# A change to a kernel

A Trainium2 kernel in raw Bass. Each change is traced through the code before it is run; then its result is given, and at the end why.

## The inputs

From the reference program:

~~~python
D_MODEL = 1024
BATCH = 1
SEQ = 256
DEPTH = 1
PLE_DIM = 256
EPS = 1e-6
LRU_WIDTH = 1024
LRU_BLOCKS = 8
LRU_BLOCK = LRU_WIDTH // LRU_BLOCKS
LRU_CONV = 4
LRU_C = 8.0
N_HEADS = 8
HEAD_DIM = 128
N_KV_HEADS = 2
GROUP = N_HEADS // N_KV_HEADS
ATTN_WIDTH = N_HEADS * HEAD_DIM
KV_WIDTH = N_KV_HEADS * HEAD_DIM
IDX_HEADS = 8
IDX_DIM = 64
TOPK_MAX = 256
Q_BLOCK = 128
N_BUCKETS = 32
MAX_DISTANCE = 128
D_FF = 3072
FFN_CONV = 3
IN_SPLITS = (LRU_WIDTH, LRU_WIDTH, ATTN_WIDTH, KV_WIDTH, KV_WIDTH,
             IDX_HEADS * IDX_DIM, IDX_DIM, IDX_HEADS, D_MODEL, D_MODEL)
IN_WIDTH = sum(IN_SPLITS)
CHUNK = 64
LEFT_CHUNKS = 8
BAND = (LEFT_CHUNKS + 1) * CHUNK
NEG = -1e30
A_HEADS = 8
A_HEAD_DIM = 64
A_WIDTH = A_HEADS * A_HEAD_DIM
REL_CLIP = 128
B_HEADS = 4
B_HEAD_DIM = 64
B_V_DIM = 2 * B_HEAD_DIM
B_QK_WIDTH = B_HEADS * 2 * B_HEAD_DIM
B_WIDTH = B_HEADS * B_V_DIM
T5_BUCKETS = 32
T5_MAX_DIST = 128
N_BRANCH = 2
D_FF_2 = 2816
_drawn_inputs = setup_inputs
def setup_inputs(seed=0):
    out = dict(first_inputs(seed))
    for name, value in second_inputs(seed + 1).items():
        if name != "x":
            out[name + "_2"] = value
    return out
def setup_inputs(seed=0):
    import zlib
    import numpy as np
    out = dict(_drawn_inputs(seed))
    spreads = {}
    factors = {'lru_conv_b': 3.221,
     'lru_ba': 64.0,
     'lru_bx': 40.198,
     'q_norm': 7.33,
     'k_norm': 8.0,
     'ffn_conv_b': 8.0,
     'ple_norm': 6.156,
     'ffn1_norm_2': 3.158,
     'b_gate_2': 8.0,
     'rel_bias_a_2': 22.392,
     'lambda_q2_2': 45.432,
     'lambda_k2_2': 200.0,
     'subln_g_2': 3.654,
     'ffn2_norm_2': 3.857,
     'lambda_k1_2': 2.898}
    for name, (base, spread) in spreads.items():
        noise = np.random.default_rng([zlib.crc32(name.encode()), seed]).standard_normal(out[name].shape)
        drawn = base * np.exp(spread * noise) if base else spread * noise
        out[name] = __import__('jax').numpy.asarray(drawn.astype(out[name].dtype))
    for name, factor in factors.items():
        out[name] = (out[name] * factor).astype(out[name].dtype)
    return out
~~~

## The kernel

This version passes the check below. Parts that the changes do not touch are left out, as marked.

~~~python
import math
from contextlib import ExitStack
import numpy as np
import concourse.bass as bass
from concourse import mybir
F32 = mybir.dt.float32
F32R = mybir.dt.float32r
ACT = mybir.ActivationFunctionType
ALU = mybir.AluOpType
AX = mybir.AxisListType.X
P = 128
T = 256
D = 1024
K = D // P
# ... lines 15 to 20 left out
RING = 3
SLOT = 2048
LOADED = 96
REL = 384
UNIT_COUNTS = [("KI", 1), ("QI", 2), ("K", 1), ("V", 1), ("Q", 4), ("LX0", 1), ("LG0", 1), ("LX1", 1), ("LG1", 1),
               ("LX2", 1), ("LG2", 1), ("LX3", 1), ("LG3", 1), ("RI0", 1), ("GA", 4), ("RI1", 1), ("GB", 4),
               ("YB", 4), ("YA", 4), ("WO", 4),
               ("UP1", H1), ("DN1", 24), ("PR", 1), ("PG", 4), ("UP2", H2), ("DN2", 24),
# ... lines 29 to 35 stand in the diff
    U[_name] = len(FIRST_GROUP)
    for _m in range(_n):
        FIRST_GROUP.append(len(LAST_READER))
        UNIT_NAME.append(_name)
        for _ in range(GROUPS.get(_name, 1)):
# ... lines 41 to 46 left out
READ_BY = {e: [0] for e in "AD"}
# ... lines 48 to 66 left out
POOL_LOWS = {0: 5, 2: 3, 4: 5}
LATE_BEFORE = {0: 0, 2: 3, 4: 8}
LO, _at = {}, 0
for _name, _n in [("N0", POOL_LOWS[0]), ("Y0", 2), ("Y1", 2), ("MRG1", 4), ("H1", H1), ("P", 1),
                  ("N2", POOL_LOWS[2]), ("H2", H2), ("N4", POOL_LOWS[4]), ("MRG2", 4), ("H3", H2)]:
    LO[_name] = _at
    _at += _n
HI, _at = {}, 0
# ... lines 75 to 81 stand in the diff
              [("lru_conv_w", 32), ("lru_conv_b", 8), ("lru_lambda", 8), ("q_norm", 1), ("k_norm", 1), ("ffn_norm", 8),
               ("ple_norm", 8), ("ffn1_norm_2", 8), ("mix_norm_2", 8), ("ffn2_norm_2", 8), ("final_norm_2", 8),
# ... lines 84 to 96 left out
for _e, _work in {6: dict(S=6), 8: dict(S=8, T=6), 9: dict(O=6), 10: dict(S=10, T=8), 11: dict(O=8), 12: dict(S=12, T=10),
                  13: dict(O=10), 14: dict(S=14, T=12), 15: dict(O=12), 16: dict(S=16, T=13), 17: dict(O=13),
                  18: dict(T=14), 19: dict(O=14)}.items():
    MIX2[_e] = _work
def tiles_turned(t):
    return (t, t + 1) if t < 12 else (t,)
# ... lines 103 to 109 stand in the diff
NORMS = ["mix_norm", "ffn_norm", "ple_norm", "ffn1_norm_2", "mix_norm_2", "ffn2_norm_2", "final_norm_2"]
def bucket_one_hots():
# ... lines 112 to 121 left out
def build(nc, A, onehots, out):
    with ExitStack() as ctx:
        def sb(name, shape, dt=F32):
            return ctx.enter_context(nc.sbuf_tensor(name, shape, dt))
        def sem(name):
            return ctx.enter_context(nc.semaphore(name))
        raw = sb("raw", [P, RING, SLOT])
        wh = sb("wh", [P, RING, SLOT], F32R)
        wl = sb("wl", [P, RING, SLOT], F32R)
        x = sb("x", [P, K, T])
        parts = sb("parts", [P, H1 + K, 2, T], F32R)
        hx, xx = parts[:, 0:H1, :, :], parts[:, H1:H1 + K, :, :]
        xh, xl = xx[:, :, 0, :], xx[:, :, 1, :]
        hh, hl = hx[:, :, 0, :], hx[:, :, 1, :]
        page_x = sb("page_x", [P, K, T])
        page_g = sb("page_g", [P, K, T])
        page_y = sb("page_y", [P, K, T])
        page_q = sb("page_q", [P, K, T])
        bias8 = sb("bias8", [P, 8, T])
        bias4 = sb("bias4", [P, 4, T])
        vals = sb("vals", [P, 2048])
        logit = sb("logit", [P, 4, 512])
        turned = sb("turned", [P, 2, 512])
        mask = sb("mask", [P, 2, T])
        kt1 = sb("kt1", [P, 512])
        root = sb("root", [P, 512])
        pT = sb("pT", [P, 2, T])
        ident = sb("ident", [P, P])
        ones = sb("ones", [P, T])
        prm = sb("prm", [P, 256])
# ... lines 152 to 157 left out
        nmax = sb("nmax", [P, 4, 4])
        esum = sb("esum", [P, 4, 4])
        eps = sb("eps", [P, 1])
        scrap = sb("scrap", [P, 1])
# ... lines 162 to 167 stand in the diff
        banks = [psum[:, i, :] for i in range(8)]
# ... lines 169 to 175 stand in the diff
        table3 = nc.dram_tensor("table3", (4, REL), F32).ap()
        xtok = page_x[:, :, :].rearrange("p k t -> p (k t)").rearrange("p (i d) -> p i d", i=2)
        conv, gate_b = page_x, page_x
        lgate, prod = page_g, page_g
        squares = page_y
        v1 = vals[:, 0:512]
        qidx = vals[:, 512:1536].rearrange("p (m t) -> p m t", m=4)
        kidx = vals[:, 1536:1792]
        widx = vals[64:72, 1792:2048]
# ... lines 185 to 189 left out
        prow = page_g[:, 0:len(PARAM_ROWS), 0:P]
# ... lines 191 to 200 left out
        def param(name, r=0):
            c = COLUMN[name] + r
            return prm[:, c:c + 1] if isinstance(c, int) else prm[:, bass.ds(c, 1)]
        x_loaded = [sem("x_loaded0"), sem("x_loaded1")]
        gain_loaded, gain_turned, gain_ready = sem("gain_loaded"), sem("gain_turned"), sem("gain_ready")
        p_loaded, prm_loaded, misc_loaded = sem("p_loaded"), sem("prm_loaded"), sem("misc_loaded")
        loaded = [[sem(f"loaded{h}_{i}") for i in range(RING)] for h in range(2)]
        rounded = sem("rounded")
        rest = sem("rest")
        mm_done = sem("mm_done")
        read_a, read_d = sem("read_a"), sem("read_d")
        low_copied, prod_done, main_added = sem("low_copied"), sem("prod_done"), sem("main_added")
        lo_done = sem("lo_done")
# ... lines 214 to 216 left out
        x_turned, x_copied = sem("x_turned"), sem("x_copied")
# ... lines 218 to 223 left out
        sq_done, stat_done, root_done, diag_done, inv_done = (
            sem("sq_done"), sem("stat_done"), sem("root_done"), sem("diag_done"), sem("inv_done"))
        xn_done, xh_done = sem("xn_done"), sem("xh_done")
        hsq, hstat, hroot, hdiag, hinv, hnorm = sem("hsq"), sem("hstat"), sem("hroot"), sem("hdiag"), sem("hinv"), sem("hnorm")
        s_done, relu_done, logit_done, exp_done, prob_done = sem("s_done"), sem("relu_done"), sem("logit_done"), sem("exp_done"), sem("prob_done")
        score_acc, masked, topk_done, mask_done = sem("score_acc"), sem("masked"), sem("topk_done"), sem("mask_done")
# ... lines 230 to 233 left out
        wi_turned, wi_ready, ki_twice = sem("wi_turned"), sem("wi_ready"), sem("ki_twice")
        ob_copied = sem("ob_copied")
# ... lines 236 to 242 stand in the diff
        added = sem("added")
        last_add = sem("last_add")
# ... lines 245 to 250 left out
        def group(u):
            return FIRST_GROUP[u]
# ... lines 253 to 255 left out
        def bank(g):
            g_pr, g_qa = group(U["PR"]), group(U["QA"])
            if g_pr <= g < group(U["UP2"]):
                return banks[(1, 3, 5)[(g - g_pr) % 3]]
            if g_qa <= g < group(U["WO2"]):
                return banks[(1, 2, 0)[(g - g_qa) % 3]]
            return banks[g % 3]
# ... lines 263 to 266 left out
        def low_part(base, n=2):
            return psum[:, base:base + n, T:2 * T]
# ... lines 269 to 275 stand in the diff
        def _(sp):
            xin = A["x"][0].rearrange("(i p) d -> p i d", p=P)
            for h in range(2):
                for i in range(2):
                    sp.dma_start(xtok[:, i, h * 512:(h + 1) * 512], xin[:, i, h * 512:(h + 1) * 512]).then_inc(x_loaded[h], 16)
            def view(name):
                return A[name][0].rearrange("(k p) n -> p k n", p=P)
            def load(u, pieces, i3=0):
                if u >= RING:
                    sp.wait_ge(rest, u - behind(u) + 1 + 3 * i3)
                transfers = pieces(raw[:, u % RING, half(u) * SLOT // 2:])
                for dst, src in transfers:
                    sp.dma_start(dst, src).then_inc(loaded[half(u)][u % RING], LOADED // len(transfers))
            def cols(name, c0, n=256):
                def pieces(slot):
                    k = SLOT // n
                    return [(slot.rearrange("p (k n) -> p k n", k=k), view(name)[:, 0:k, c0:c0 + n])]
                return pieces
# ... lines 294 to 299 stand in the diff
                            a = a.rearrange("l j d -> l (j d)")
                        src = a.rearrange("l (r p) -> (l r) p", p=P) if len(a.shape) == 2 else a.rearrange("(r p) -> r p", p=P)
                        sp.dma_start(prow[r:r + n, t, :], src).then_inc(prm_loaded, 16)
                        r += n
                sp.dma_start(rb32, A["rel_bias"]).then_inc(misc_loaded, 16)
                with nc.allow_non_contiguous_dma(reason="128 elements"):
                    sp.dma_start(t532, A["t5_bias_2"].rearrange("h b -> b h")).then_inc(misc_loaded, 16)
                sp.dma_start(hot, onehots).then_inc(misc_loaded, 16)
                for v, name in enumerate(("lambda_q1_2", "lambda_k1_2", "lambda_q2_2", "lambda_k2_2")):
                    sp.dma_start(lamv[:, v, :], A[name].to_broadcast([P, 64])).then_inc(misc_loaded, 16)
                sp.dma_start(ptok, A["p"][0, 0].rearrange("(i q) d -> q i d", q=P)).then_inc(p_loaded, 16)
                sp.wait_ge(consts, CONSTS)
                sp.dma_start(clip_table[:, 127:383], A["rel_bias_a_2"][0, :, 0:256]).then_inc(clip_loaded, 16)
            def shifted(tab, nh):
                return bass.AP(tab.tensor, tab.offset, [[1, P], [REL, nh], [1, T]])
            w_in = view("w_in")
# ... lines 316 to 318 left out
            for m in range(2):
                load(U["QI"] + m, cols("w_in", 3584 + 256 * m))
            small_loads()
            for name, c0, n in (("K", 3072, 1), ("V", 3328, 1), ("Q", 2048, 4), ("LX0", 0, 1), ("LG0", 1024, 1),
# ... lines 323 to 330 stand in the diff
                    sp.dma_start(table2, clip_table).then_inc(table_out[1], 16)
            def gates(m):
# ... lines 333 to 365 left out
            def load_down(name, w, parts):
                wv = A[w][0].rearrange("(k p) n -> p k n", p=P)
                for c in range(K):
                    k0 = 0
# ... lines 370 to 397 left out
        def backwards(view):
            ap = [list(d) for d in view.ap]
            step, n = ap[-1]
            return bass.AP(view.tensor, view.offset + (P - 1) * step, ap[:-1] + [[P * step, n // P], [-step, P]])
        def by_half(view):
            ap = [list(d) for d in view.ap]
            step, n = ap[-1]
            return bass.AP(view.tensor, view.offset, ap[:-1] + [[P * step, n // P], [step, P]])
# ... lines 406 to 408 left out
        def o_view(t):
            if t < 12:
                i, heads = HEAD_GROUPS[t % 6]
                part = slice(0, P)
# ... lines 413 to 416 left out
            else:
                i, heads = DIFF_TILES[t - 12]
                part, tiles = slice(0, P), slice(4 + heads[0], 4 + heads[-1] + 1)
# ... lines 420 to 425 left out
        def _(act):
            def round_unit(u, i3=0):
                act.wait_ge(loaded[half(u)][u % RING], LOADED * (LOADS[u] + 1) + LOADED * i3)
                if u >= RING:
                    act.wait_ge(mm_done, group(u - behind(u) + 1) + 3 * i3)
                act.activation(place(wh, u), place(raw, u), ACT.Copy).then_inc(rounded, 1)
            def group_done(g, i3=0):
                act.wait_ge(mm_done, g + 1 + 3 * i3)
            def evac(g, dst, src=None, func=ACT.Copy, **kw):
                group_done(g)
                act.activation(dst, bank(g)[:, :] if src is None else src, func, **kw).then_inc(read_a, 1)
            def square_x(event, value, k0, nk):
                act.wait_ge(event, value)
                act.activation(squares[:, k0:k0 + nk, :], x[:, k0:k0 + nk, :], ACT.Square).then_inc(sq_done, 1)
            def preload(func):
                act.activation(scrap[:, :], ones[:, 0:1], func)
            def rms_root(n):
                act.wait_ge(stat_done, n + 1)
                for i in range(2):
                    ins = act.activation(rms[:, i:i + 1], sum_banks[i][:, 0:1], ACT.Sqrt, bias=eps[:, :], scale=1.0 / D)
                ins.then_inc(root_done, 1)
            def copy_inv(n):
                act.wait_ge(inv_done, n + 1)
                act.activation(root[:, T:2 * T], stat_bank[:, 0:T], ACT.Copy).then_inc(inv_copied, 1)
            def norm_high(n):
                for k in range(K):
# ... lines 452 to 478 stand in the diff
            act.activation(table[0:4, 1, :], o_bank[0:4, 0:REL], ACT.Copy).then_inc(tab_sb, 1)
            act.wait_ge(tab_sb, 2)
            act.dma_start(table1, table[:, 0, :]).then_inc(table_out[0], 16)
            act.dma_start(table3, table[0:4, 1, :]).then_inc(table_out[2], 16)
            act.wait_ge(p_turned, 1)
# ... lines 484 to 493 stand in the diff
            act.wait_ge(lam_ready, 1)
            act.activation(lam[:, 2:4], lam[:, 0:2], ACT.Exp).then_inc(act_seq, 1)
            act.wait_ge(act_seq, 1)
            act.activation(cvec[:, 1, :], cvec[:, 0, :], ACT.Ln, bias=1.0).then_inc(act_seq, 1)
            act.wait_ge(act_seq, 3)
            act.activation(cvec[:, 2, :], cvec[:, 1, :], ACT.Copy, scale=-4.0).then_inc(act_seq, 1)
            act.activation(gsub[:, :], param("subln_g_2"), ACT.Copy, scale=-0.8).then_inc(act_seq, 1)
            def qk_raw(n, g, dst):
                group_done(g)
                if n >= 2:
                    act.wait_ge(hstat, n - 1)
                src = backwards(bank(g)[:, :]) if n else by_half(bank(g)[:, :])
                act.activation(by_half(logit[:, 2 + n % 2, :]), src, ACT.Square).then_inc(hsq, 1)
                evac(g, by_half(dst), src)
# ... lines 508 to 520 left out
            def exps(a):
# ... lines 522 to 524 left out
                for n in range(len(heads)):
                    part = logit[:, a % 4, n * w:(n + 1) * w]
# ... lines 527 to 535 left out
            def o_high(t):
                part, tiles, tok, src = o_view(t)
# ... lines 538 to 541 left out
                act.activation(hh[part, tiles, tok], src, ACT.Copy).then_inc(oh_done, 1)
            def first_tap(m):
                g = group(U[f"LX{m}"])
                group_done(g)
                for s in range(2):
                    n = 2 * m + s
                    act.activation(conv[:, n, :], bank(g)[:, s * T:(s + 1) * T], ACT.Identity, bias=param("lru_conv_b", n),
                                   scale=param("lru_conv_w", 24 + n)).then_inc(tap_done, 1)
            def split_conv(m):
                act.wait_ge(read_d, READ_BY["D"][group(U[f"LX{m}"]) + 1])
                act.activation(hh[:, 2 * m:2 * m + 2, :], conv[:, 2 * m:2 * m + 2, :], ACT.Copy).then_inc(conv_high, 1)
# ... lines 553 to 563 stand in the diff
            round_unit(7)
            qk_raw(1, 5, page_q[:, 0:2, :].rearrange("p a t -> p (a t)"))
# ... lines 566 to 600 left out
            def lru_tanhs(b, blocks):
# ... lines 602 to 604 left out
                for n in blocks:
# ... lines 606 to 608 left out
                    act.activation(li[:, n, :], bank(g)[:, T:2 * T], ACT.Tanh, bias=param("lru_bx", 4 * b + n),
                                   scale=0.5).then_inc(read_a, 1)
# ... lines 611 to 742 left out
            def ffn_down(name, n):
                preload(ACT.Sqrt)
                def square(c):
                    xc, slot = x[:, c:c + 1, :], 0 if c == 0 else 3 if c == 7 else 2 - c % 2
                    if 1 <= c < 7:
                        act.wait_ge(added, ADDED[n] + c - 2)
                    act.wait_ge(read_d, READ_BY["D"][group(U[name]) + 3 * c + 3])
                    if n in UNSCALED:
                        act.activation(xh[:, c:c + 1, :], xc, ACT.Copy, scale=param(NORMS[n], c)).then_inc(ux_high, 1)
                    act.activation(squares[:, slot:slot + 1, :], xc, ACT.Square).then_inc(sq_done, 1)
                for r in range(3):
                    round_unit(U[name] + 3 + r)
                for c in range(8):
                    square(c)
                    units = range(U[name] + 3 * c + 6, U[name] + 3 * c + 9) if c < 6 else range(U[name] + 24, U[name] + 26) if c < 7 else ()
                    for u in units:
                        if u < N_UNITS:
                            round_unit(u)
# ... lines 761 to 819 left out
                    for t in tiles_turned(MIX2[e]["T"]):
# ... lines 821 to 831 left out
                    exps(MIX2[e]["S"])
                    exps(MIX2[e]["S"] + 1)
# ... lines 834 to 942 left out
        def _(dve):
# ... lines 944 to 948 left out
            def need(n):
                dve.wait_ge(dve_seq, n)
# ... lines 951 to 958 stand in the diff
                dve.wait_ge(root_done, n + 1)
                need(mark(dve.reciprocal(rms[:, :], rms[:, :])))
                diag = root[:, 0:T].rearrange("p (i t) -> p i t", i=2)
                dve.tensor_tensor(diag, ident[:, :].unsqueeze(1).to_broadcast([P, 2, P]),
                                  rms[:, :].unsqueeze(2).to_broadcast([P, 2, P]), ALU.mult).then_inc(diag_done, 1)
            def norm_tiles(n):
                if n in UNSCALED:
                    dve.wait_ge(inv_copied, UNSCALED[n] + 1)
                    inv = root[:, T:2 * T]
                else:
                    dve.wait_ge(inv_done, n + 1)
                    inv = stat_bank[:, 0:T]
                for k in range(K):
                    dve.scalar_tensor_tensor(out=squares[:, k, :], in0=x[:, k, :], scalar=param(NORMS[n], k),
                                             in1=inv, op0=ALU.mult, op1=ALU.mult).then_inc(xn_done, 1)
                for k in range(POOL_LOWS[n], K):
                    dve.wait_ge(xh_done, HI[f"N{n}"] + k + 1)
                    high, low, t0 = normed(n)
                    dve.tensor_tensor(low[:, t0 + k, :], squares[:, k, :], high[:, t0 + k, :].bitcast(F32), ALU.subtract).then_inc(late_lows, 1)
            def normalize(n):
                norm_diag(n)
                norm_tiles(n)
            def unscaled_low(n, k0, nk):
                high, low, t0 = unscaled(n)
                for k in range(k0, k0 + nk):
                    dve.wait_ge(ux_high, 8 * UNSCALED[n] + k + 1)
                    dve.scalar_tensor_tensor(out=low[:, t0 + k, :], in0=x[:, k, :], scalar=param(NORMS[n], k),
                                             in1=high[:, t0 + k, :].bitcast(F32), op0=ALU.mult, op1=ALU.subtract).then_inc(ux_low, 1)
            def norm_behind(n, u):
# ... lines 988 to 991 left out
                rest_unit(u + 1)
                norm_diag(n)
# ... lines 994 to 1006 stand in the diff
            need(n)
# ... lines 1008 to 1017 stand in the diff
                i, heads = HEAD_GROUPS[n]
# ... lines 1019 to 1050 left out
            def choose(i):
# ... lines 1052 to 1056 left out
                mark(dve.tensor_tensor_scan(r, ones[:, 0:w], e, 0.0, ALU.mult, ALU.add))
                need(mark(dve.tensor_scalar(count[:, 1:2], count[:, 0:1], -1.0, float(TOPK), ALU.mult, ALU.add)))
                need(mark(dve.scalar_tensor_tensor(out=e, in0=r, scalar=count[:, 1:2], in1=e, op0=ALU.is_le, op1=ALU.mult)))
                need(mark(dve.tensor_tensor(c, c, e, ALU.add)))
# ... lines 1061 to 1066 stand in the diff
            add_scores(2)
            add_scores(3)
            head_diag(0, root[:, :])
            rest_unit(7)
# ... lines 1071 to 1084 left out
            def logits(a):
# ... lines 1086 to 1088 left out
                if a < 12:
                    bias = bias8[:, heads[0]:heads[-1] + 1:2, keys]
                else:
                    bias = bias4[:, heads[0] // 2:heads[-1] // 2 + 1, keys]
# ... lines 1093 to 1254 left out
            def ffn_up(name, n_hidden, acts, lows, with_conv, n):
# ... lines 1256 to 1260 left out
                def scale_unit(r, i):
                    j = r % 3
                    if with_conv:
                        dve.wait_ge(read_d, READ_BY["D"][group(U[name]) + r + 1] + 3 * i)
                        dve.wait_ge(inv_copied, UNSCALED[n] + 1)
                        for half_of, signal in ((0, scaled), (1, value_scaled)):
                            part = page_x[:, 2 * j + half_of, :]
# ... lines 1268 to 1306 left out
                    for r in range(3):
                        one(r, i)
# ... lines 1309 to 1315 stand in the diff
                    xc = x[:, c:c + 1, :]
                    dve.wait_ge(mm_done, g + 3 * c + 3)
                    main, low = main_part(down_base(name, c), 1), low_part(down_base(name, c), 1)
                    first = dve.scalar_tensor_tensor(out=xc, in0=main, scalar=scale, in1=xc, op0=ALU.mult, op1=ALU.add)
                    if c == 7:
                        first.then_inc(read_d, 1)
# ... lines 1322 to 1324 left out
                    dve.scalar_tensor_tensor(out=xc, in0=low, scalar=scale, in1=xc, op0=ALU.mult, op1=ALU.add).then_inc(read_d, 1)
                for r in range(3):
                    rest_unit(U[name] + 3 + r)
                for c in range(8):
                    if c == 7 and U[name] + 24 < N_UNITS:
                        rest_unit(U[name] + 24)
                    add(c)
                    if n in UNSCALED and c < 7:
                        unscaled_low(n, c, 1)
                    if c < 6:
# ... lines 1335 to 1342 stand in the diff
            ffn_down("DN1", 1.0)
            normalize(2)
            rest_unit(U["PR"] + 2)
            for m in range(4):
                part, pr = page_x[:, 2 * m:2 * m + 2, :], page_g[:, 2 * m:2 * m + 2, :]
                for n, (a, b) in enumerate(((0, 2),) if m < 3 else ((0, 1), (1, 2))):
                    if m == 3 and n == 0:
                        dve.wait_ge(gate_half, 1)
                    else:
                        dve.wait_ge(read_a, READ_BY["A"][group(U["PG"] + m) + 1])
                    at = 2 * (m + n)
                    dve.tensor_tensor(part[:, a:b], part[:, a:b], pr[:, a:b], ALU.mult).then_inc(ple_mul, 1)
                    dve.wait_ge(ple_mul, at + 1)
                    xp = x[:, 2 * m + a:2 * m + b, :]
                    dve.tensor_tensor(xp, xp, part[:, a:b], ALU.add).then_inc(ple_mul, 1)
# ... lines 1358 to 1414 left out
        def _(pe):
# ... lines 1416 to 1443 left out
            def unit_ready(u, i3=0):
                pe.wait_ge(rest, u + 1 + 3 * i3)
            def half_pair(u, s, passes=(0, 1, 2), before=None, high=xh, low=xl, t0=0):
                for k in range(K):
                    if before:
                        before(k)
                    for j in passes:
                        w = (wl if j == 2 else wh)[:, u % RING, k * 256 + s * P:k * 256 + s * P + P]
                        ins = mm(bank(group(u))[:, s * T:(s + 1) * T], w, (low if j == 1 else high)[:, t0 + k, :],
                                 start=(k == 0 and j == 0), stop=(k == K - 1 and j == passes[-1] and 1 in passes))
                return ins
            def low_ready(n, k):
                if k < POOL_LOWS[n]:
                    pe.wait_ge(lo_done, LO[f"N{n}"] + k + 1)
                else:
                    pe.wait_ge(late_lows, LATE_BEFORE[n] + k - POOL_LOWS[n] + 1)
# ... lines 1460 to 1479 left out
            def pair(u, i3=0, free=True, parts=(xh, xl, 0)):
                unit_ready(u, i3)
                g = group(u)
                if free:
                    bank_free(g)
                x_parts = dict(zip(("high", "low", "t0"), parts))
                half_pair(u, 0, **x_parts)
                half_pair(u, 1, **x_parts).then_inc(mm_done, 1)
            def tokens(u, parts=(xh, xl, 0)):
                high, low, t0 = parts
                unit_ready(u)
                g = group(u)
                bank_free(g)
                s = u % RING
                for i in range(2):
                    ps = bank(g)[:, i * 256:(i + 1) * 256]
                    tok = slice(i * P, i * P + P)
                    for k in range(K):
                        c = slice(k * 256, k * 256 + 256)
                        mm(ps, high[:, t0 + k, tok], wh[:, s, c], start=(k == 0), stop=False)
                        mm(ps, high[:, t0 + k, tok], wl[:, s, c], start=False, stop=False)
                        ins = mm(ps, low[:, t0 + k, tok], wh[:, s, c], start=False, stop=(k == K - 1))
                ins.then_inc(mm_done, 1)
            def sum_tile(square, first, last):
# ... lines 1504 to 1515 stand in the diff
                unit_ready(u)
                bank_free(group(u))
                half_pair(u, 0, before=lambda k: pe.wait_ge(ux_low, 8 * j + k + 1), **x_parts)
                sum_added_down(n, 0)
                sum_added_down(n, 1)
                half_pair(u, 1, **x_parts).then_inc(mm_done, 1)
# ... lines 1522 to 1525 left out
                half_pair(u + 1, 1, **x_parts).then_inc(mm_done, 1)
            def up_first_two(u, n, both, t0):
                before = group(U[{1: "WO", 3: "PG", 5: "WO2"}[n]])
                signal, readers = (read_a, READ_BY["A"]) if n == 3 else (read_d, READ_BY["D"])
                unit_ready(u)
                pe.wait_ge(signal, readers[before + (2 if n == 3 else 1)])
# ... lines 1532 to 1562 left out
            def spread_inv(n):
                pe.wait_ge(diag_done, n + 1)
                mm(stat_bank[:, 0:T], ones[:, 0:P], root[:, 0:T], start=True, stop=True).then_inc(inv_done, 1)
# ... lines 1566 to 1571 left out
            def key_spread():
                pe.wait_ge(hdiag, 1)
                mm(stat_bank[:, :], ones[:, 0:P], root[:, :], start=True, stop=True).then_inc(hinv, 1)
            def qk_stat(n):
                pe.wait_ge(hsq, n + 1)
                head_stat(n, logit[:, 2 + n % 2, :], o_bank)
            def keep_clock(n, u):
# ... lines 1579 to 1586 stand in the diff
                for kk in range(2):
                    for i in range(2):
# ... lines 1589 to 1611 stand in the diff
                ins = pe.transpose(score_bank[0][:, a:b], prow[0:b - a, t, :], ident[0:b - a, 0:b - a])
            ins.then_inc(prm_turned, 1)
            pe.wait_ge(misc_loaded, 16 * 7)
            mm(turn_bank[0:8, 0:REL], rb32, hot[:, 0:REL], start=True, stop=True).then_inc(tab_mm, 1)
            mm(o_bank[0:4, 0:REL], t532, hot[:, REL:2 * REL], start=True, stop=True).then_inc(tab_mm, 1)
            pe.wait_ge(p_loaded, 16)
            pe.wait_ge(gain_ready, 1)
            for kk in range(2):
# ... lines 1620 to 1631 stand in the diff
                elif n >= 8:
                    pe.wait_ge(logit_done, n - 7)
# ... lines 1634 to 1671 left out
            def values(t):
                part, _, _, _ = o_view(t)
# ... lines 1674 to 1689 left out
                for n, h in enumerate(heads):
                    for kt in range(i + 1):
                        b = n * (i + 1) + kt
                        if t < 12:
                            for odd in range(2):
                                c = kt * 512 + (h + odd) * 64
                                ins = mm(o_bank[64 * odd:64 * odd + 64, n * P:(n + 1) * P], va[:, c:c + 64],
                                         turned[:, odd, b * P:(b + 1) * P], start=(kt == 0), stop=(kt == i))
                        else:
                            v = vb[:, kt * 512 + h * P:kt * 512 + h * P + P]
# ... lines 1700 to 1715 stand in the diff
            pair(6)
            qk_stat(1)
            for n in range(1, 4):
                pair(6 + n)
# ... lines 1720 to 1723 left out
            pe.wait_ge(read_a, READ_BY["A"][group(U["Q"] + 3) + 1])
# ... lines 1725 to 1799 left out
            def ffn_down(name, pieces, lows, n):
                u0, g0 = U[name], group(U[name])
                hidden = parts[:, HIDDEN["UP" + name[2]]:H1 + K, :, :]
                def one(c):
                    ps = banks[down_base(name, c)]
                    pe.wait_ge(read_d, READ_BY["D"][g0] + c - 2)
                    k0 = 0
# ... lines 1807 to 1829 left out
            pe.wait_ge(lo_done, LO["P"] + 1)
            for m in range(4):
                g = group(U["PR"]) + m
                bank_free(g)
                for s in range(2):
                    for k in range(2):
                        ins = three(bank(g)[:, s * T:(s + 1) * T], U["PR"] % RING, k * D + (2 * m + s) * P, hh[:, k, :], hl[:, k, :],
                                    k == 0, k == 1)
                ins.then_inc(mm_done, 1)
                if m == 0:
# ... lines 1840 to 1846 stand in the diff
            unit_ready(U["PG"])
            half_pair(U["PG"], 1, high=hh, low=hl, t0=16).then_inc(mm_done, 1)
# ... lines 1849 to 1870 left out
                    for t in tiles_turned(MIX2[e]["T"]):
# ... lines 1872 to 1933 left out
~~~

## The check

Each version is built for the chip and then run in the instruction-level simulator with its race detector on. The run must end, and the outputs must be finite and agree with the reference within bounds. A version can fail by a data race, a semaphore race, a deadlock, NaN or inf, wrong values, a read of memory that it has not written, or a refusal by the build. The simulator fills memory that was never written with NaN and refuses most reads of bytes that still belong to an earlier tile.

## Change 1, to the kernel above

~~~diff
--- before.py
+++ after.py
@@ -29,7 +29,7 @@
                ("QA", 3), ("KA", 1), ("VA", 2), ("QB", 2), ("KB", 2), ("VB", 2), ("GA'", 4), ("GB'", 4),
                ("BA", 2), ("BB", 2), ("WO2", 4), ("UP3", H2), ("DN3", 24)]
 GROUPS = {"RI0": 4, "RI1": 4, "PR": 4, "BA": 2, "BB": 2}
-READER = {n: "A" for n in ("KI", "QI", "K", "V", "Q", "LG0", "LG1", "LG2", "LG3", "RI0", "GA", "RI1", "GB", "PR",
+READER = {n: "A" for n in ("V", "Q", "LG0", "LG1", "LG2", "LG3", "RI0", "GA", "RI1", "GB", "PR",
                            "PG", "KA", "VA", "QB", "KB", "VB", "GA'", "GB'")}
 U, FIRST_GROUP, LAST_READER, UNIT_NAME = {}, [], [], []
 for _name, _n in UNIT_COUNTS:
@@ -75,7 +75,7 @@
 for _name, _n in [("N0", K), ("MRG1", 4), ("N2", K), ("N4", K), ("MRG2", 4)]:
     HI[_name] = _at
     _at += _n
-SQ = [0, 4, 9, 17, 22, 30, 35, 43]
+SQ = [0, 2, 7, 15, 20, 28, 33, 41]
 ADDED = [0, 0, 5, 11, 16, 22, 27]
 ACC_END = [4, 8, 10, 12, 14, 16]
 PARAM_ROWS = [[("mix_norm", 8)],
@@ -103,7 +103,7 @@
 def outputs_split(t):
     return t + 1 if t < 6 else 7 + (t - 6) // 2 if t < 12 else 10 + t - 12
 CONSTS = 4
-UNSCALED = {1: 0, 3: 1, 4: 2, 5: 3}
+UNSCALED = {0: 0, 1: 1, 3: 2, 4: 3, 5: 4}
 WRITTEN = {0: 0, 2: 1, 4: 2}
 SCALED_BEFORE = {1: 0, 3: H1, 5: H1 + H2}
 HIDDEN = {"UP1": K, "UP2": 0, "UP3": 0}
@@ -162,6 +162,7 @@
         rms = sb("rms", [P, 2])
         hrms = sb("hrms", [P, 8])
         qinv = sb("qinv", [P, 16])
+        msq = sb("msq", [P, 2, 2])
         kgain = sb("kgain", [P, 1])
         table = sb("table", [8, 2, REL])
         psum = ctx.enter_context(nc.psum_tensor("psum", [P, 8, 512], F32))
@@ -169,7 +170,7 @@
         score_bank = banks[3:5]
         turn_bank, o_bank, stat_bank = banks[5], banks[6], banks[7]
         sum_banks = (stat_bank, o_bank)
-        turned_x = (banks[0], banks[3], banks[2], banks[1])
+        turned_x = (banks[3], banks[4], banks[5], banks[6])
         fin_banks = [banks[1], banks[3], banks[5], banks[0]]
         table1 = nc.dram_tensor("table1", (8, REL), F32).ap()
         table2 = nc.dram_tensor("table2", (8, REL), F32).ap()
@@ -236,7 +237,7 @@
         lru_exp, lru_sq, lru_m2, lru_mult, lru_h, lru_ix = (
             sem("lru_exp"), sem("lru_sq"), sem("lru_m2"), sem("lru_mult"), sem("lru_h"), sem("lru_ix"))
         merged_done = sem("merged_done")
-        early_half = sem("early_half")
+        early_round, early_half = sem("early_round"), sem("early_half")
         ux_high, ux_low = sem("ux_high"), sem("ux_low")
         inv_copied = sem("inv_copied")
         scaled, value_scaled = sem("scaled"), sem("value_scaled")
@@ -269,7 +270,7 @@
         def down_base(name, c):
             return RING_BASE[((H1 if name == "DN1" else H2) + c) % 3]
         def unscaled(n):
-            return (hh, hl, 0) if n == 1 else (xh, xl, 0)
+            return (hh, hl, 16) if n == 0 else (hh, hl, 0) if n == 1 else (xh, xl, 0)
         def normed(n):
             return (hh, hl, 16) if n in (2, 4) else (xh, xl, 0)
         @block.sync
@@ -294,6 +295,8 @@
             def small_loads():
                 for t, rows in enumerate(PARAM_ROWS[1:], 1):
                     r = 0
+                    if t == 2:
+                        load(U["K"], cols("w_in", 3072))
                     for name, n in rows:
                         a = A[name]
                         if len(a.shape) == 3:
@@ -323,8 +326,10 @@
                                 ("LX1", 256, 1), ("LG1", 1280, 1), ("LX2", 512, 1), ("LG2", 1536, 1),
                                 ("LX3", 768, 1), ("LG3", 1792, 1)):
                 for m in range(n):
-                    load(U[name] + m, cols("w_in", c0 + 256 * m))
+                    if name != "K" and (name, m) != ("Q", 0):
+                        load(U[name] + m, cols("w_in", c0 + 256 * m))
                 if name == "V":
+                    load(U["Q"], cols("w_in", 2048))
                     sp.wait_ge(table_out[0], 16)
                     sp.dma_start(bias8[:, :, :], shifted(table1, 8)).then_inc(bias_in[0], 16)
                     sp.wait_ge(clip_ready, 1)
@@ -452,27 +457,45 @@
                     act.wait_ge(xn_done, K * WRITTEN[n] + k + 1)
                     high, _, t0 = normed(n)
                     act.activation(high[:, t0 + k, :], squares[:, k, :], ACT.Copy).then_inc(xh_done, 1)
+            def round_half(u, s, signal):
+                act.wait_ge(loaded[0][u], LOADED)
+                part = [t[:, u, :].rearrange("p (k n) -> p k n", n=256)[:, :, s * P:(s + 1) * P] for t in (wh, raw)]
+                act.activation(part[0], part[1], ACT.Copy).then_inc(signal, 1)
+            def square_tokens(h):
+                act.wait_ge(x_loaded[h], 32)
+                for i in range(2):
+                    ins = act.activation(page_q[:, 4 * h + 2 * i:4 * h + 2 * i + 2, :].rearrange("p a t -> p (a t)"), xtok[:, i, h * 512:(h + 1) * 512],
+                                         ACT.Square, accum_out=msq[:, h, i:i + 1])
+                ins.then_inc(sq_done, 1)
+            def gained_high(k0, nk):
+                for k in range(k0, k0 + nk):
+                    act.wait_ge(x_turned, k // 2 + 1)
+                    act.activation(hh[:, 16 + k, :], turned_x[k // 2][:, (k % 2) * T:(k % 2 + 1) * T], ACT.Copy,
+                                   scale=param("mix_norm", k)).then_inc(ux_high, 1)
             act.dma_start(prow[0:8, 0, :], A["mix_norm"].rearrange("l (r p) -> (l r) p", p=P)).then_inc(gain_loaded, 16)
             act.wait_ge(consts, CONSTS)
             preload(ACT.Sqrt)
-            for e in range(4):
-                square_x(x_copied, e + 1, 2 * e, 2)
             act.wait_ge(gain_turned, 1)
-            act.activation(prm[:, 0:8], score_bank[1][:, 0:8], ACT.Copy).then_inc(gain_ready, 1)
+            act.activation(prm[:, 0:8], stat_bank[:, T:T + 8], ACT.Copy).then_inc(gain_ready, 1)
+            square_tokens(0)
+            act.wait_ge(gain_ready, 1)
+            gained_high(0, 8)
             round_unit(0)
-            rms_root(0)
-            round_unit(1)
-            norm_high(0)
+            round_half(1, 0, early_round)
+            square_tokens(1)
+            round_half(1, 1, rounded)
+            act.wait_ge(stat_done, 1)
+            act.activation(rms[:, :], msq[:, 0, :], ACT.Sqrt, bias=eps[:, :], scale=1.0 / D).then_inc(root_done, 1)
             round_unit(2)
+            copy_inv(0)
+            round_unit(3)
+            act.wait_ge(read_d, 1)
+            act.dma_start(kidx[64:128, :], kidx[0:64, :]).then_inc(ki_twice, 16)
+            round_unit(4)
             act.wait_ge(prm_turned, 1)
             c = COLUMN["lru_ba"]
             act.activation(prm[:, 8:c], score_bank[0][:, 8:c], ACT.Copy)
             act.activation(prm[:, c:PARAM_START[4]], score_bank[0][:, c:PARAM_START[4]], ACT.Copy, scale=0.5).then_inc(prm_ready, 1)
-            group_done(0)
-            act.activation(kidx[0:64, :], bank(0)[0:64, 0:T], ACT.Copy)
-            act.activation(by_half(widx), backwards(bank(0)[64:72, 0:T]), ACT.Copy).then_inc(read_a, 1)
-            act.wait_ge(read_a, 1)
-            act.dma_start(kidx[64:128, :], kidx[0:64, :]).then_inc(ki_twice, 16)
             act.wait_ge(tab_mm, 1)
             act.activation(table[:, 0, :], turn_bank[0:8, 0:REL], ACT.Copy).then_inc(tab_sb, 1)
             act.wait_ge(tab_mm, 2)
@@ -484,10 +507,7 @@
             act.activation(pT[:, :, :], score_bank[1][:, :], ACT.Copy).then_inc(p_ready, 1)
             act.wait_ge(wi_turned, 1)
             act.activation(wi_s[:, :], stat_bank[:, 0:16], ACT.Copy, scale=8 ** -0.5).then_inc(wi_ready, 1)
-            round_unit(3)
-            evac(1, by_half(vals[:, 512:1024]), backwards(bank(1)[:, :]))
-            round_unit(4)
-            evac(2, by_half(vals[:, 1024:1536]), backwards(bank(2)[:, :]))
+            norm_high(0)
             c = COLUMN["lru_lambda"]
             act.wait_ge(prm_ready, 1)
             act.activation(cvec[:, 0, :], prm[:, c:c + 8], ACT.Exp, scale=-1.0).then_inc(act_seq, 1)
@@ -553,11 +573,15 @@
             def gate_raw(m):
                 evac(group(U[f"LG{m}"]), lgate[:, 2 * m:2 * m + 2, :])
             round_unit(5)
-            qk_raw(0, 3, kt1[:, :])
+            act.wait_ge(read_d, READ_BY["D"][group(U["K"]) + 1])
+            act.activation(logit[:, 2, :], kt1[:, :], ACT.Square).then_inc(hsq, 1)
             relu(0)
             relu(1)
             round_unit(6)
-            evac(4, v1)
+            group_done(4)
+            for i in range(2):
+                v = act.activation(v1[:, i * T:(i + 1) * T], bank(4)[:, i * T:(i + 1) * T], ACT.Copy, scale=rms[:, i:i + 1])
+            v.then_inc(read_a, 1)
             head_root(0, o_bank, 4)
             relu(2)
             relu(3)
@@ -951,8 +975,8 @@
             def rest_unit(u, i3=0):
                 dve.wait_ge(rounded, u + 1 + 3 * i3)
                 dve.tensor_tensor(place(wl, u), place(raw, u), place(wh, u).bitcast(F32), ALU.subtract).then_inc(rest, 1)
-            def rest_half(u, s, signal):
-                dve.wait_ge(rounded, u + 1)
+            def rest_half(u, s, signal, event, value):
+                dve.wait_ge(event, value)
                 part = [t[:, u % RING, :].rearrange("p (k n) -> p k n", n=256)[:, :, s * P:(s + 1) * P] for t in (wl, raw, wh)]
                 dve.tensor_tensor(part[0], part[1], part[2].bitcast(F32), ALU.subtract).then_inc(signal, 1)
             def norm_diag(n):
@@ -994,13 +1018,38 @@
                 rest_unit(u + 2)
                 if n in WRITTEN:
                     norm_tiles(n)
-            for e in range(4):
+            def gained_low(k0, nk):
+                for k in range(k0, k0 + nk):
+                    dve.wait_ge(ux_high, k // 2 * 2 + 2)
+                    dve.scalar_tensor_tensor(out=hl[:, 16 + k, :], in0=turned_x[k // 2][:, (k % 2) * T:(k % 2 + 1) * T],
+                                             scalar=param("mix_norm", k), in1=hh[:, 16 + k, :].bitcast(F32),
+                                             op0=ALU.mult, op1=ALU.subtract).then_inc(ux_low, 1)
+            def copy_x(e):
                 dve.wait_ge(x_turned, e + 1)
                 dve.tensor_copy(x[:, 2 * e:2 * e + 2, :], turned_x[e][:, :]).then_inc(x_copied, 1)
+            gained_low(0, 8)
             rest_unit(0)
-            dve.wait_ge(gain_ready, 1)
-            normalize(0)
-            rest_unit(1)
+            rest_half(1, 0, early_half, early_round, 1)
+            dve.wait_ge(sq_done, 2)
+            dve.tensor_tensor(msq[:, 0, :], msq[:, 0, :], msq[:, 1, :], ALU.add).then_inc(stat_done, 1)
+            rest_half(1, 1, rest, rounded, 2)
+            norm_diag(0)
+            rest_unit(2)
+            dve.wait_ge(mm_done, 1)
+            dve.wait_ge(inv_copied, 1)
+            dve.tensor_tensor(kidx[0:64, :], bank(0)[0:64, 0:T], root[0:64, T:2 * T], ALU.mult)
+            dve.tensor_tensor(by_half(widx), backwards(bank(0)[64:72, 0:T]), backwards(root[64:72, T:2 * T]), ALU.mult).then_inc(read_d, 1)
+            for e in range(4):
+                copy_x(e)
+            rest_unit(3)
+            def scaled_queries(m):
+                dve.wait_ge(mm_done, group(U["QI"]) + m + 1)
+                for s in range(2):
+                    ins = dve.tensor_tensor(by_half(qidx[:, 2 * m + s, :]), backwards(bank(group(U["QI"]) + m)[:, s * T:(s + 1) * T]),
+                                            backwards(root[:, T:2 * T]), ALU.mult)
+                ins.then_inc(read_d, 1)
+            scaled_queries(0)
+            rest_unit(4)
             dve.wait_ge(misc_loaded, 16 * 7)
             for v in range(2):
                 n = mark(dve.tensor_tensor(lamp[:, v, :], lamv[:, 2 * v, :], lamv[:, 2 * v + 1, :], ALU.mult))
@@ -1008,10 +1057,14 @@
             dve.reduce_sum(lam[:, 0:2], lamp, AX).then_inc(lam_ready, 1)
             dve.wait_ge(clip_loaded, 16)
             dve.tensor_copy(clip_table[:, 0:127], clip_table[:, 127:128].to_broadcast([8, 127])).then_inc(clip_ready, 1)
+            scaled_queries(1)
+            dve.wait_ge(x_copied, 4)
+            norm_tiles(0)
             dve.wait_ge(prm_ready, 1)
-            rest_unit(2)
-            rest_unit(3)
-            rest_unit(4)
+            dve.wait_ge(mm_done, group(U["K"]) + 1)
+            for s in range(2):
+                ins = dve.tensor_tensor(kt1[:, s * T:(s + 1) * T], bank(group(U["K"]))[:, s * T:(s + 1) * T], root[:, T:2 * T], ALU.mult)
+            ins.then_inc(read_d, 1)
             dve.wait_ge(wi_ready, 1)
             acc = [0]
             def add_scores(n):
@@ -1061,6 +1114,7 @@
                 dve.tensor_scalar(mask[:, i, 0:w], c, -1.0, -NEG, ALU.add, ALU.mult).then_inc(topk_done, 1)
             gains_ready = mark(dve.tensor_scalar(kgain[:, :], param("k_norm"), param("q_norm"), P ** -0.5, ALU.mult, ALU.mult))
             rest_unit(5)
+            dve.wait_ge(lo_done, LO["N0"] + POOL_LOWS[0])
             add_scores(0)
             add_scores(1)
             rest_unit(6)
@@ -1309,7 +1363,7 @@
                 for r in range(3 * loops, n_hidden):
                     one(r)
                 product(n_hidden - 1)
-            def ffn_down(name, scale, n=0):
+            def ffn_down(name, scale, n=None):
                 g = group(U[name])
                 downs = ("DN1", "DN2", "DN3").index(name)
                 def add(c):
@@ -1335,8 +1389,8 @@
                         for r in range(3):
                             rest_unit(U[name] + 3 * c + 6 + r)
                 if name == "DN1":
-                    rest_half(U[name] + 25, 0, early_half)
-                    rest_half(U[name] + 25, 1, rest)
+                    rest_half(U[name] + 25, 0, early_half, rounded, U[name] + 26)
+                    rest_half(U[name] + 25, 1, rest, rounded, U[name] + 26)
             ffn_up("UP1", H1, 0, "H1", True, 1)
             mask_bias(1, bias8)
             mask_bias(2, bias4)
@@ -1504,12 +1558,6 @@
                 for i in range(2):
                     ins = mm(sum_banks[i][:, 0:1], square[:, i * P:(i + 1) * P], ones[:, 0:1], start=first, stop=last)
                 return ins
-            def sum_squares(event, k0, nk):
-                pe.wait_ge(sq_done, event)
-                for k in range(k0, k0 + nk):
-                    ins = sum_tile(squares[:, k, :], k == 0, k == K - 1)
-                if k0 + nk == K:
-                    ins.then_inc(stat_done, 1)
             def first_two(u, n):
                 j = UNSCALED[n]
                 x_parts = dict(zip(("high", "low", "t0"), unscaled(n)))
@@ -1579,8 +1627,12 @@
                 for _ in range(n):
                     mm(turn_bank[:, 0:T], wh[:, u % RING, 0:P], wh[:, u % RING, 0:T], start=True, stop=True)
             pe.wait_ge(consts, CONSTS)
-            for _ in range(3):
-                mm(turn_bank[:, 0:T], ones[:, 0:P], ones[:, :], start=True, stop=True)
+            def keep_clock(n):
+                for _ in range(n):
+                    mm(bank(1)[:, 0:T], ones[:, 0:P], ones[:, :], start=True, stop=True)
+            keep_clock(2)
+            pe.wait_ge(gain_loaded, 16)
+            pe.transpose(stat_bank[:, T:T + 8], prow[0:8, 0, :], ident[0:8, 0:8]).then_inc(gain_turned, 1)
             for e in range(4):
                 if e % 2 == 0:
                     pe.wait_ge(x_loaded[e // 2], 32)
@@ -1589,23 +1641,28 @@
                         c = (2 * e + kk) * P
                         ins = pe.transpose(turned_x[e][:, kk * T + i * P:kk * T + (i + 1) * P], xtok[:, i, c:c + P], ident[:, :])
                 ins.then_inc(x_turned, 1)
-            pe.wait_ge(gain_loaded, 16)
-            pe.transpose(score_bank[1][:, 0:8], prow[0:8, 0, :], ident[0:8, 0:8]).then_inc(gain_turned, 1)
-            for e in range(4):
-                sum_squares(e + 1, 2 * e, 2)
+                if e % 2:
+                    keep_clock(e)
+            pe.wait_ge(rounded, 1)
+            w = [slice(k * 72, k * 72 + 72) for k in range(K)]
+            for k in range(K):
+                pe.wait_ge(ux_high, k + 1)
+                mm(bank(0)[0:72, 0:T], wh[:, 0, w[k]], hh[:, 16 + k, :], start=(k == 0), stop=False)
+            for k in range(K):
+                pe.wait_ge(ux_low, k + 1)
+                mm(bank(0)[0:72, 0:T], wh[:, 0, w[k]], hl[:, 16 + k, :], start=False, stop=False)
             unit_ready(0)
-            keep_clock(6, 0)
+            for k in range(K):
+                ins = mm(bank(0)[0:72, 0:T], wl[:, 0, w[k]], hh[:, 16 + k, :], start=False, stop=(k == K - 1))
+            ins.then_inc(mm_done, 1)
+            raw_parts = dict(zip(("high", "low", "t0"), unscaled(0)))
+            pe.wait_ge(early_half, 1)
+            half_pair(1, 0, **raw_parts)
+            unit_ready(1)
             spread_inv(0)
-            keep_clock(6, 0)
-            for k in range(K):
-                pe.wait_ge(xh_done, HI["N0"] + k + 1)
-                w = slice(k * 72, k * 72 + 72)
-                mm(bank(0)[0:72, 0:T], wh[:, 0, w], xh[:, k, :], start=(k == 0), stop=False)
-                mm(bank(0)[0:72, 0:T], wl[:, 0, w], xh[:, k, :], start=False, stop=False)
-            for k in range(K):
-                low_ready(0, k)
-                ins = mm(bank(0)[0:72, 0:T], wh[:, 0, k * 72:k * 72 + 72], xl[:, k, :], start=False, stop=(k == K - 1))
-            ins.then_inc(mm_done, 1)
+            half_pair(1, 1, **raw_parts).then_inc(mm_done, 1)
+            pair(2, parts=unscaled(0))
+            pe.wait_ge(x_copied, 4)
             pe.wait_ge(prm_loaded, 16 * sum(len(r) for r in PARAM_ROWS[1:]))
             for t in range(1, len(PARAM_ROWS)):
                 a, b = PARAM_START[t], PARAM_START[t + 1]
@@ -1620,12 +1677,10 @@
                 for i in range(2):
                     ins = pe.transpose(score_bank[1][:, kk * T + i * P:kk * T + (i + 1) * P], ptok[:, i, kk * P:(kk + 1) * P], ident[:, :])
             ins.then_inc(p_turned, 1)
-            pe.wait_ge(read_a, 1)
+            pe.wait_ge(read_d, 1)
             for i in range(2):
                 ins = pe.transpose(stat_bank[:, 8 * i:8 * i + 8], widx[:, i * P:(i + 1) * P], ident[64:72, 64:72])
             ins.then_inc(wi_turned, 1)
-            pair(1)
-            pair(2)
             def score_free(n):
                 if 2 <= n < 8:
                     pe.wait_ge(relu_done, n - 1)
@@ -1700,16 +1755,19 @@
                             ins = mm(o_bank[part, n * P:(n + 1) * P], v, turned[:, t % 2, b * P:(b + 1) * P],
                                      start=(kt == 0), stop=(kt == i))
                 ins.then_inc(o_done, 2 if t < 12 else 1)
-            pair(3)
+            pair(3, parts=unscaled(0))
             pe.wait_ge(tab_sb, 2)
             pe.wait_ge(p_ready, 1)
             pe.wait_ge(wi_ready, 1)
-            pe.wait_ge(read_a, 3)
+            pe.wait_ge(read_d, READ_BY["D"][group(U["QI"]) + 2])
             pe.wait_ge(ki_twice, 16)
             dots(0)
-            tokens(4)
+            tokens(4, unscaled(0))
             qk_stat(0)
             dots(2)
+            for k in range(K):
+                pe.wait_ge(xh_done, HI["N0"] + k + 1)
+                low_ready(0, k)
             pair(5)
             key_spread()
             dots(4)
@@ -1840,7 +1898,7 @@
                     sum_added_down(2, 1)
                 if m == 1:
                     spread_inv(2)
-            pe.wait_ge(early_half, 1)
+            pe.wait_ge(early_half, 2)
             bank_free(group(U["PG"]))
             half_pair(U["PG"], 0, (0, 2), lambda k: pe.wait_ge(xh_done, HI["N2"] + k + 1), hh, hl, 16)
             half_pair(U["PG"], 0, (1,), lambda k: low_ready(2, k), hh, hl, 16)
~~~

### Trace

1. The diff, hunk by hunk.
- `READER`: KI, QI and K leave "A", so their PSUM readers count on `read_d`.
- `SQ` drops by 2 from entry 1. `UNSCALED` gains 0, and its other indices move up by one.
- New tile `msq` [P,2,2]; `turned_x` becomes banks 3, 4, 5, 6; new semaphore `early_round`; `unscaled(0)` is `(hh, hl, 16)`.
- SP: K is loaded inside `small_loads` at t == 2, and the first Q unit right after V.
- ACT: `round_half`, `square_tokens` (into page_q and `msq`), `gained_high`; a new start-up order; `kt1` squared from SBUF; V scaled by `rms`.
- DVE: `rest_half` takes its event; `gained_low`, `copy_x`, `scaled_queries`, the KI and K scaling; `norm_tiles(0)` moves later; a `lo_done` wait; `ffn_down` default n is None.
- PE: `sum_squares` goes, a second `keep_clock` appears, KI/QI/K/V run on hh/hl 16..23, and the final `early_half` wait is 2.

2. Counters. `sq_done` gets one increment per `square_tokens` call, 2 in all, against 4 before; `SQ[1]` is 2. `ux_high` and `ux_low` each get 8 before norm 1, which now has index 1, so `8 * UNSCALED[n]` fits. `copy_inv(0)` supplies the extra `inv_copied`. `stat_done` gets its first increment from DVE, long before PE makes the second. `early_half` gets 1 from unit 1 and 1 from DN1; PE waits 1, then 2. With 0 in `UNSCALED`, the old default n=0 would have run `unscaled_low` in DN1; `n=None` prevents it. The counts agree.

3. Input banks. PE turns x into banks 3..6. ACT reads bank 3 + k//2 after `x_turned` ≥ k//2+1. DVE reads the same bank after `ux_high` ≥ `k // 2 * 2 + 2`, so for k=0 both ACT reads of bank 3 are done, and for k=7 all 8 are. Could ACT and DVE meet in one bank, which the Trainium skill (PSUM) calls a collision even for two reads? That wait excludes it, and `copy_x` follows on DVE. PE reuses banks 3..6 only after `pe.wait_ge(x_copied, 4)`.

4. Gains and bank 7. PE writes `stat_bank[:, T:T+8]`; ACT copies it under `gain_turned`, then waits for its own `gain_ready` before using it as scale. `spread_inv(0)` writes columns 0:T of that bank after `diag_done`, which follows root_done and so the ACT read. `copy_inv(0)` reads them; the widx transposes overwrite them only after `read_d` ≥ 1, behind DVE's `inv_copied` wait. Ordered.

5. Statistics. `msq[:, h, i]` is a per-partition token sum. DVE adds the two halves after `sq_done` ≥ 2; ACT takes the root after `stat_done` ≥ 1; `norm_diag(0)` inverts it after `root_done`. When ACT scales V by `rms[:, i:i+1]`, is it the inverse? ACT has passed `copy_inv(0)`, whose `inv_done` follows the reciprocal. V rows are tokens of half i, so the axis matches.

6. Weights. Unit 0 makes `rounded` 1; unit 1's halves give `early_round` 1, then `rounded` 2; units 2, 3, 4 give 3, 4, 5. DVE's `rest` follows as 1 to 5. Each half is 8 strips of 128 from 256, the `s * P` strips that `half_pair` reads. PE starts half 0 after `early_half` ≥ 1 and half 1 after `rest` ≥ 2. Its start flag on half 1 clears bits, not the finished data of half 0.

7. Could SP stall? K (unit 3) waits `rest` ≥ 1, V 2, Q 3. Rest 1 needs x, the gain and KI, issued earlier; rest 2 and 3 need the QI units, issued before `small_loads`. Units 4 and 5 keep their order, and the loop skips K and Q 0. No cycle here.

8. Group 0. PE waits for `rounded`, every `ux_high`, every `ux_low`, then `unit_ready(0)`; the 24 matmuls start once and stop once. DVE reads bank 0 after `mm_done` ≥ 1. The widx operands and output all start at partition 64; one input is PSUM, one SBUF. Tokens are reversed inside each 128-column half for both the bank and `root`, so inverse and token match. `by_half` only reshapes.

9. `read_d` and bank reuse. KI gives 1, QI 2 and 3, K 4. Group 3 reuses bank 0 after 1, group 4 bank 1 after 2, group 5 bank 2 after 3. For QI, s=0,1 write qidx 0,1, and m=1 writes 2,3: the same 1024 columns as the old evacuations. The kidx DMA waits `read_d` ≥ 1; the dots wait for 3 and `ki_twice`.

10. Deadlock in the middle stretch. DVE needs `rounded` 5, so ACT must reach `round_unit(4)`: that needs V loaded and `mm_done` ≥ 2, both available. DVE then waits misc and clip loads, queued after K and independent of DVE from there. `scaled_queries(1)` needs `mm_done` 3 from `pair(2)`, which needs rest 3. ACT goes on through prm, tables, p and `wi_turned`, which PE does after `read_d` ≥ 1, and reaches `norm_high(0)`, fed by DVE's `norm_tiles(0)`. K's scaling needs `pair(3)`, whose rest 4 is already given. `hsq` 1 then comes from ACT. No cycle appears.

11. Same-engine reads on DVE. x is written by `copy_x` and read by `norm_tiles(0)` after an explicit `x_copied` ≥ 4. `kt1` is read again only behind the hsq/hstat chain. `root[:, T:2*T]` is last read for K, before `head_diag(0, ...)` overwrites it.

12. Delayed page_y. `norm_tiles(0)` now runs beside the start of scoring. Pool reads squares for k 0..4; DVE waits `lo_done` for these before `add_scores(0)`, and for k 5..7 DVE itself has waited `xh_done`. PE waits all `xh_done` and lows before `pair(5)`. The output buffer of `relu` is left out, as are further aliases of page_q, which `square_tokens` now writes early; neither can be charged.

13. `keep_clock` is redefined with one argument. All printed calls pass one, and its bank(1) output is overwritten by group 1's starting matmul on the same engine. A two-argument call in left-out lines would break the build, but none is printed.

14. Space. `msq` adds 16 bytes. The printed tiles come to 227,060 bytes with H1=24; the whole total cannot be formed, but a passing kernel needs only a few more bytes.

15. Weighing. No printed line yields a fault. The riskiest access is DVE's read of the turned x in the banks ACT is reading, closed by `dve.wait_ge(ux_high, k // 2 * 2 + 2)`. What remains open is the unseen aliases of page_q and page_y and the reused helper name. The forecast is a pass.

Verdict before the run: it passes the check (chance of passing: 66 in 100).

### Result

The version passed the check. It also gave the right result on a Trainium2 chip.

## Why change 1 passed

A near version failed with a data race:

~~~text
RaceCondition: Single-core race (core 0)
WRITE(page_y) without proper synchronization with prior op READ(page_y) which is Pool instruction #11, but this WRITE is only synchronized with Pool instructions through #10.
Prior Instruction I-2002 :  PL TensorTensor wait:S[xh_done]>=1 out=[dt.float32r@parts_set+12544:[[16384, 128], [1, 256]]] in=[dt.float32@page_y_set:[[2048, 128], [1, 256]], dt.float32@parts_set+12288:[[16384, 128], [1, 256]]] op=AluOpType.subtract  update:S[lo_done]++1
[cut]
~~~

From that version to this one:

~~~diff
--- before.py
+++ after.py
@@ -1115,4 +1115,5 @@
             gains_ready = mark(dve.tensor_scalar(kgain[:, :], param("k_norm"), param("q_norm"), P ** -0.5, ALU.mult, ALU.mult))
             rest_unit(5)
+            dve.wait_ge(lo_done, LO["N0"] + POOL_LOWS[0])
             add_scores(0)
             add_scores(1)
~~~

The place where the near version broke is page_y, the `squares` tile. `norm_tiles(0)` writes the normalised x there, and Pool then reads tiles k = 0 to 4 (`POOL_LOWS[0]` is 5) to form the low parts.

In the kernel before the change, PE's first group called `low_ready(0, k)`. `mm_done`, the widx copy, `wi_turned` and `wi_ready` therefore carried Pool's completion to DVE before `add_scores(0)`.

The change runs group 0 on the unnormalised parts, so `wi_ready` no longer implies any Pool read. ACT's `xh_done` does not either: it only lets Pool start. PE's new `low_ready` loop comes after `dots(0)` and `dots(2)`.

The line `dve.wait_ge(lo_done, LO["N0"] + POOL_LOWS[0])` waits for 0 + 5 = 5 and restores the order. Without it, the near version's message names I-2002, Pool's subtract on page_y tile 0 (wait `xh_done` ≥ 1, update `lo_done`), and a page_y write synchronized only through Pool #10. The printed part of the message does not name the writer, and the body of `add_scores` is left out; since a wait on DVE cures the race, the writer is likely DVE's score work, or else work that waits for DVE.

The rule, from the message and the code: when one engine writes over a buffer that another engine reads, a wait on the signal that lets the reader start is not enough; here the wait has to carry the reader's completion, directly or, as `wi_ready` did before the change, through other engines.

The trace in hindsight. The forecast was right. Step 12 decided it: "DVE waits `lo_done` for these before `add_scores(0)`" is the line whose absence raced in the near version. It did not say that `wi_ready` carried this order before the change. Step 15 put the greatest risk elsewhere, at the `ux_high` wait; the near run points to page_y. Recounted: `lo_done` waits for 5, group 0 has 24 matmuls, `ux_high` reaches 8 before norm 1, and the printed tiles without `msq` make 227,060 bytes. The pass settles the doubts over page_q and page_y aliases, the reused `keep_clock` name and the space. Steps 12, 13 and 14 rested partly on left-out lines, as they said; so did step 11 for the later reads of `kt1`, without saying so, and steps 7 and 10 used the unprinted `behind`.

To carry over. When early matrix work stops depending on normalised tiles, check whether its completion used to order another engine's reads of the shared staging buffer before that buffer's next write, and find the wait on the reader's own completion that replaces it.
